# A change to a kernel

A Trainium2 kernel in raw Bass for eight cores. Each change is traced through the code before it is run; then its result is given, and at the end why.

## The inputs

From the reference program:

~~~python
D_MODEL = 1024
BATCH = 8
SEQ = 2048
DEPTH = 1
HEAD_DIM = 64
ATTN_GROUPS = ((128, 1), (512, 4), (2048, 16))
HEADS_PER_GROUP = 8
N_HEADS = HEADS_PER_GROUP * len(ATTN_GROUPS)
ATTN_WIDTH = N_HEADS * HEAD_DIM
ATTN_OUT = HEADS_PER_GROUP * HEAD_DIM
POOL_WINDOWS = (2, 4, 8, 16)
POOL_WIDTH = D_MODEL // 2
POOL_GROUP = POOL_WIDTH // len(POOL_WINDOWS)
D_FF = ((8 * D_MODEL // 3 + 255) // 256) * 256
ROPE_THETA = 10000.0
RMS_EPS = 1e-6
Q_BLOCK = 64
NEG_INF = -1e30
IN_SPLITS = (POOL_WIDTH, ATTN_WIDTH, ATTN_WIDTH, ATTN_WIDTH, D_MODEL, D_MODEL)
IN_WIDTH = sum(IN_SPLITS)
kernel_name = "hybrid_pool_dilated_attn_gated_encoder"
def setup_inputs(seed: int = 0) -> dict:
    key = jax.random.key(seed)
    ks = jax.random.split(key, 16)
    f32 = jnp.float32
    def w(k, shape, fan_in):
        return jax.random.normal(k, shape, f32) * (fan_in ** -0.5)
    def gain(k):
        return 1.0 + 0.05 * jax.random.normal(k, (DEPTH, D_MODEL), f32)
    return {
        "x": jax.random.normal(ks[0], (BATCH, SEQ, D_MODEL), f32),
        "norm_mix_pre": gain(ks[1]),
        "w_in": w(ks[2], (DEPTH, D_MODEL, IN_WIDTH), D_MODEL),
        "w_pool_grp": w(ks[3], (DEPTH, len(POOL_WINDOWS), POOL_GROUP, POOL_GROUP), POOL_GROUP),
        "pool_scale": 1.0 + 0.1 * jax.random.normal(ks[4], (DEPTH, POOL_WIDTH), f32),
        "w_pool_br": w(ks[5], (DEPTH, POOL_WIDTH, D_MODEL), POOL_WIDTH),
        "w_attn_br": w(ks[6], (DEPTH, ATTN_OUT, D_MODEL), ATTN_OUT),
        "w_out": w(ks[7], (DEPTH, D_MODEL, D_MODEL), D_MODEL),
        "norm_mix_post": gain(ks[8]),
        "norm_ffn_pre": gain(ks[9]),
        "w_ffn_gate": w(ks[10], (DEPTH, D_MODEL, D_FF), D_MODEL),
        "w_ffn_up": w(ks[11], (DEPTH, D_MODEL, D_FF), D_MODEL),
        "w_ffn_down": w(ks[12], (DEPTH, D_FF, D_MODEL), D_FF),
        "norm_ffn_post": gain(ks[13]),
    }
~~~

## The kernel

This version passes the check below. Parts that the changes do not touch are left out, as marked.

~~~python
import numpy as np
from contextlib import ExitStack
import concourse.bass as bass
import concourse.mybir as mybir
from concourse.bass_utils import run_bass_kernel_spmd
F32 = mybir.dt.float32
BF16 = mybir.dt.bfloat16
ALU = mybir.AluOpType
AF = mybir.ActivationFunctionType
S = 2048
D = 1024
NT = 16
DFF = 2816
NF = 22
EPS = 1e-6
POOL_R = (1, 2, 4, 8)
GROUP_DIL = (1, 4, 16)
ARENA_WORDS = 52900
_CACHE = {}
class Tracker:
    def __init__(self, nc, es):
        self.nc = nc
        self.es = es
        self.q = {e: [] for e in ("pe", "act", "dve", "pool", "sp")}
        self.sem = {}
        self.cnt = {}
        self.seen = {e: {} for e in self.q}
        self.lastw = {}
        self.readers = {}
        self.log = []
        for e in ("pe", "act", "dve", "pool"):
            self._mk(e)
    def _mk(self, name):
        self.sem[name] = self.es.enter_context(self.nc.semaphore(name))
        self.cnt[name] = 0
# ... lines 36 to 47 left out
    def _waits(self, eng, deps):
        need = {}
        for (s, v) in deps:
            if eng == "pe" and s == "pe":
                continue
            if s == "pe" and v > self.cnt["pe"]:
                raise AssertionError("wait on a future PE mark")
            if self.seen[eng].get(s, 0) < v:
                need[s] = max(need.get(s, 0), v)
        for s, v in need.items():
            self.seen[eng][s] = v
            sem = self.sem[s]
            self.log.append((eng, "wait", s, v))
            self.q[eng].append(lambda e, sem=sem, v=v: e.wait_ge(sem, v))
    def _record(self, tok, reads, writes):
        for r in reads:
            d = self.readers.setdefault(r, {})
            d[tok[0]] = max(d.get(tok[0], 0), tok[1])
        for w in writes:
            self.lastw[w] = tok
            self.readers[w] = {}
    def op(self, eng, fn, reads=(), writes=(), mark=True):
        psr = tuple(r for r in reads if isinstance(r, tuple) and r[0] == "ps")
        if psr:
            writes = tuple(writes) + psr
        self._waits(eng, self._deps(reads, writes))
        if mark:
            self.cnt[eng] += 1
            sem = self.sem[eng]
            self.q[eng].append(lambda e, fn=fn, sem=sem: fn(e).then_inc(sem, 1))
            tok = (eng, self.cnt[eng])
        else:
            self.q[eng].append(lambda e, fn=fn: fn(e))
            tok = (eng, self.cnt[eng] + 1)
        self.log.append((eng, "op", tok, mark))
        self._record(tok, reads, writes)
    def dma(self, qeng, key, fn, reads=(), writes=()):
        if key not in self.sem:
            self._mk(key)
        self._waits(qeng, self._deps(reads, writes))
        self.cnt[key] += 16
        sem = self.sem[key]
        self.q[qeng].append(lambda e, fn=fn, sem=sem: fn(e).then_inc(sem, 16))
        self.log.append((qeng, "dma", (key, self.cnt[key]), True))
        self._record((key, self.cnt[key]), reads, writes)
    def retoken(self, key, resources):
        for r in resources:
            self.lastw[r] = (key, self.cnt[key])
    def inherit(self, new, old):
        got = {}
        for o in old:
            t = self.lastw.get(o)
            for s, v in ([t] if t else []) + list(self.readers.get(o, {}).items()):
                got[s] = max(got.get(s, 0), v)
        for n in new:
            d = self.readers.setdefault(n, {})
            for s, v in got.items():
                d[s] = max(d.get(s, 0), v)
    def barrier(self):
        deps = [(s, c) for s, c in self.cnt.items() if c > 0]
        for eng in self.q:
            self._waits(eng, deps)
def build_program(dbg=None, stop_after=99):
    nc = bass.Bass("TRN2", target_bir_lowering=False)
    def din(name, shape):
        return nc.dram_tensor(name, list(shape), F32, kind="ExternalInput").ap()
# ... lines 114 to 121 left out
    w_fg = din("w_fg", (D, DFF))
    w_fu = din("w_fu", (D, DFF))
    w_fd = din("w_fd", (DFF, D))
# ... lines 125 to 129 left out
    y = nc.dram_tensor("y", [S, D], F32, kind="ExternalOutput").ap()
    mx_dram = nc.dram_tensor("mx_dram", [128, 8192], BF16, kind="Internal").ap()
    dbg_out = {}
    if dbg:
        for name, shape in dbg.items():
            dbg_out[name] = nc.dram_tensor("dbg_" + name, list(shape), F32, kind="ExternalOutput").ap()
    with ExitStack() as es:
        arena = es.enter_context(nc.sbuf_tensor("arena", [128, ARENA_WORDS], F32))
        ps = es.enter_context(nc.psum_tensor("ps", [128, 4096], F32))
        tk = Tracker(nc, es)
        _CACHE['tk'] = tk
        def f32v(off, n):
            return arena[:, off:off + n]
        def bfv(off, nwords):
            return arena[:, off:off + nwords].bitcast(BF16)
        def bank(k, n=1):
            return ps[:, k * 512:(k + n) * 512]
        def MM(out, lhsT, rhs, start=True, stop=True, reads=(), writes=(), mark=False, shared=False):
            if shared:
                tk.op("pe", lambda e: e.matmul(out, lhsT=lhsT, rhs=rhs, start=start, stop=stop, skip_group_check=True),
                      reads, writes, mark)
            else:
                tk.op("pe", lambda e: e.matmul(out, lhsT=lhsT, rhs=rhs, start=start, stop=stop), reads, writes, mark)
        def TR(out, in_, reads=(), writes=(), mark=False):
            tk.op("pe", lambda e: e.transpose(out, in_, ident), reads, writes, mark)
        def ACT(out, in_, func, reads=(), writes=(), scale=None, accum_out=None):
            kw = {}
            if scale is not None:
                kw["scale"] = scale
            if accum_out is not None:
                kw["accum_out"] = accum_out
            tk.op("act", lambda e: e.activation(out=out, in_=in_, func=func, **kw), reads, writes)
        def TT(out, in0, in1, op, reads=(), writes=(), eng="dve"):
            tk.op(eng, lambda e: e.tensor_tensor(out=out, in0=in0, in1=in1, op=op), reads, writes)
        def STT(out, in0, scalar, in1, op0, op1, reads=(), writes=()):
            tk.op("dve", lambda e: e.scalar_tensor_tensor(out=out, in0=in0, scalar=scalar, in1=in1, op0=op0, op1=op1),
                  reads, writes)
        def TS(out, in0, s1, s2, op0, op1=None, reads=(), writes=()):
            if op1 is None:
                tk.op("dve", lambda e: e.tensor_scalar(out=out, in0=in0, scalar1=s1, scalar2=None, op0=op0), reads, writes)
            else:
                tk.op("dve", lambda e: e.tensor_scalar(out=out, in0=in0, scalar1=s1, scalar2=s2, op0=op0, op1=op1),
                      reads, writes)
        def VCOPY(out, in_, reads=(), writes=()):
            tk.op("dve", lambda e: e.tensor_copy(out=out, in_=in_), reads, writes)
        def RCP(out, in_, reads=(), writes=()):
            tk.op("dve", lambda e: e.reciprocal(out=out, in_=in_), reads, writes)
        def MEMSET(out, val, reads=(), writes=()):
            tk.op("dve", lambda e: e.memset(out, val), reads, writes)
        def DMA(qeng, key, out, in_, reads=(), writes=()):
            tk.dma(qeng, key, lambda e: e.dma_start(out=out, in_=in_), reads, writes)
        dump_n = [0]
        def DUMP(name, src, res):
            if name in dbg_out:
                tk.barrier()
                dst = dbg_out[name]
                DMA("pool", "c0", dst, src, reads=res, writes=("dbg" + name,))
                tk.barrier()
        O_HT = 0
        O_C1 = 8192
        O_SM = 13312
        A = 13824
        hT = bfv(O_HT, 8192).rearrange("p (c t) -> p c t", c=8)
        smbf = bfv(O_SM, 352)
        rotR = smbf[:, 0:128]
        ident = smbf[:, 128:256]
        mask3 = smbf[:, 256:640]
        onesb = smbf[:, 640:704]
        psc = f32v(O_SM + 352, 4)
        stat = f32v(O_SM + 360, 128)
        O_V = A + 4096
        O_QK = A + 16384
        O_WR = A + 28672
        O_WV = A + 32768
        O_CS = A + 34816
        oattnT = bfv(A, 4096).rearrange("p (j t) -> p j t", j=4)
        mixedT = bfv(O_QK + 6144, 4096).rearrange("p (g t) -> p g t", g=4)
        stat_i = [0]
        epsb = stat[:, 120:121]
        MEMSET(epsb, EPS, writes=("epsb",))
        onesf = stat[:, 56:120]
        MEMSET(onesf, 1.0, writes=("onesf",))
        ACT(stat[:, 121:122], epsb, AF.Ln, reads=("epsb",), writes=("warm",))
        ACT(stat[:, 122:123], epsb, AF.Exp, reads=("epsb",), writes=("warm",))
        def rstd_act(src_ap, src_res, junk_ap, junk_res):
            k = stat_i[0] % 14
            stat_i[0] += 1
            st = stat[:, k * 4:(k + 1) * 4]
            r = ("stat", k)
            tk.op("pool", lambda e: e.memset(st[:, 0:1], 0.0), (), (r,))
            ACT(junk_ap, src_ap, AF.Square, reads=src_res + (r,), writes=junk_res + (r,), accum_out=st[:, 0:1])
            tk.op("act", lambda e: e.activation(out=st[:, 1:2], in_=st[:, 0:1], func=AF.Ln, bias=epsb, scale=1.0 / D),
                  (r, "epsb"), (r,))
            ACT(st[:, 2:3], st[:, 1:2], AF.Exp, reads=(r,), writes=(r,), scale=-0.5)
            return st[:, 2:3], r
        g0 = f32v(O_C1, 1024)
        Wu = bfv(O_WR + 2048, 2048).rearrange("p (c f) -> p c f", c=8)
        band = bfv(O_QK + 3072, 2304).rearrange("p (g v e t) -> p g v e t", g=4, v=3, e=3)
        icnt = f32v(O_QK + 10240, 1536).rearrange("p (g v t) -> p g v t", g=4, v=3)
        wgrp = bfv(O_QK + 5376, 256).rearrange("p (g d) -> p g d", g=4)
        DMA("pool", "c0", smbf, c_bf, writes=("smbf",))
        DMA("pool", "c0", band.rearrange("p g v e t -> p (g v e t)"), c_band, writes=("C1b",))
        tk.retoken("c0", ("smbf", "C1b"))
        def late_consts():
            DMA("sp", "c2", g0, gains[0:1, :].partition_broadcast(128), writes=("C1g",))
        def late_consts2():
            DMA("sp", "c1", psc, pscale, writes=("psc",))
            DMA("sp", "c1", f32v(O_QK + 10240, 1536), c_icnt, writes=("C1i",))
            tk.retoken("c1", ("psc", "C1i"))
        DMA("pool", "w6", Wu, w_in[:, 0:512].rearrange("(c p) f -> p c f", p=128), writes=("Wu",))
        DMA("pool", "w7", wgrp, w_pgrp.rearrange("(g c) d -> c g d", c=128), writes=("wgrp",))
        wring = [bfv(O_WR + i * 512, 512).rearrange("p (c f) -> p c f", c=8) for i in range(8)]
        Wv = [bfv(O_WV + i * 1024, 1024).rearrange("p (c f) -> p c f", c=8) for i in range(2)]
        units = [(jp, g) for jp in range(4) for g in range(3)]
        def issue_qk(u):
            jp, g = units[u]
            fc = g * 4 + jp
            for m, off in enumerate((512, 2048)):
                s_ = (u % 4) * 2 + m
                DMA("pool", "w%d" % s_, wring[s_],
                    w_in[:, off + fc * 128: off + (fc + 1) * 128].rearrange("(c p) f -> p c f", p=128),
                    writes=(("wr", s_),))
        def issue_v(w):
            half, g = divmod(w, 3)
            c0 = 3584 + g * 512 + half * 256
            DMA("pool", "v%d" % (w % 2), Wv[w % 2], w_in[:, c0:c0 + 256].rearrange("(c p) f -> p c f", p=128),
                writes=(("Wv", w % 2),))
        xring = [f32v(O_V + 3072 + i * 1024, 1024) for i in range(3)]
        hbf = [bfv(O_V + 10240 + i * 512, 512) for i in range(3)]
        gb = [0]
        def gbank():
            k = gb[0] % 8
            gb[0] += 1
            return k
        def to_featmajor(i, src_bf, src_res, dstT):
            k = gbank()
            pb = bank(k).bitcast(BF16).rearrange("p (c t) -> p c t", c=8)
            for c in range(8):
                TR(pb[:, c, :], src_bf[:, c * 128:(c + 1) * 128], reads=src_res + ("smbf",), writes=(("ps", k),),
                   mark=(c == 7))
            ACT(dstT[:, :, i * 128:(i + 1) * 128], pb, AF.Copy, reads=(("ps", k),), writes=(("hT", i),))
        u_tok = bfv(A, 4096).rearrange("p (i f) -> p i f", i=16)
        p1st = {}
        def p1_s1(i):
            sl = i % 3
            DMA("sp", "x%d" % sl, xring[sl], x[i * 128:(i + 1) * 128, :], writes=(("xr", sl),))
            hb = hbf[i % 3]
            p1st[i] = rstd_act(xring[sl], (("xr", sl),), hb, (("hbf", i % 3),))
        def p1_s2(i):
            sl = i % 3
            hb = hbf[i % 3]
            rs, rr = p1st.pop(i)
            STT(hb, xring[sl], rs, g0, ALU.mult, ALU.mult, reads=(("xr", sl), rr, "C1g"), writes=(("hbf", i % 3),))
        def p1_s3(i):
            hb = hbf[i % 3]
            k = i % 4
            pb = bank(k).bitcast(BF16).rearrange("p (c t) -> p c t", c=8)
            for c in range(8):
                TR(pb[:, c, :], hb[:, c * 128:(c + 1) * 128], reads=(("hbf", i % 3), "smbf"), writes=(("ps", k),),
                   mark=(c == 7))
        def p1_s4(i):
            k = i % 4
            pb = bank(k).bitcast(BF16).rearrange("p (c t) -> p c t", c=8)
            if i % 2 == 0:
                ACT(hT[:, :, i * 128:(i + 1) * 128], pb, AF.Copy, reads=(("ps", k),), writes=(("hT", i),))
            else:
                VCOPY(hT[:, :, i * 128:(i + 1) * 128], pb, reads=(("ps", k),), writes=(("hT", i),))
        def p1_s5(i):
            k = 4 + i % 4
            for c in range(8):
                MM(bank(k), hT[:, c, i * 128:(i + 1) * 128], Wu[:, c, :], start=(c == 0), stop=(c == 7),
                   reads=(("hT", i), "Wu"), writes=(("ps", k),), mark=(c == 7))
        def p1_s6(i):
            k = 4 + i % 4
            VCOPY(u_tok[:, i, :], bank(k), reads=(("ps", k),), writes=(("u", i),))
# ... lines 305 to 312 left out
        HT_ALL = tuple(("hT", i) for i in range(NT))
        DUMP("hT", hT[:, 0, :], HT_ALL)
        def _rest():
# ... lines 316 to 319 left out
            PT = [bfv(O_C1 + 3072 + i * 256, 256) for i in range(6)]
            cosT = f32v(O_CS, 2048)
            sinT = f32v(O_CS + 2048, 2048)
            QT = [bfv(O_QK + s_ * 3072, 1024) for s_ in range(4)]
            KT = [[bfv(O_QK + s_ * 3072 + 1024 + h_ * 1024, 1024) for h_ in range(2)] for s_ in range(4)]
# ... lines 325 to 335 left out
            def vones(s_):
                tk.op("pool", lambda e, o_=Vn[s_][:, :, :, 64:128]: e.memset(o_, 1.0), (), (("Vone", s_), "pms"))
            def kzero(s_):
                for h_ in range(2):
                    z = slice(64 - 64 * h_, 128 - 64 * h_)
                    tk.op("pool", lambda e, o_=KT[s_][h_][z, :]: e.memset(o_, 0.0), (), (("Kz", s_), "pms"))
# ... lines 342 to 351 left out
            gring = wring
            def issue_gates(dc):
                for i_, off in enumerate((5120, 6144)):
                    s_ = (2 * dc + i_) % 8
                    DMA("pool", "w%d" % s_, gring[s_],
                        w_in[:, off + dc * 128: off + (dc + 1) * 128].rearrange("(c p) f -> p c f", p=128),
                        writes=(("wr", s_),))
            clock = [0.0]
            def flush_R(lag=0.0):
                while pendR and pendR[0][5] + lag <= clock[0]:
                    k, q_, outs, res, _, _ = pendR.pop(0)
                    MM(bank(k), rotR, qs[q_], start=False, stop=True, reads=(("qs", q_), "smbf"), writes=(("ps", k),),
                       mark=True, shared=True)
                    for dst, src in outs:
                        ACT(dst, src, AF.Copy, reads=(("ps", k), ("Kz", res[1])), writes=(res,))
            def pbank():
                k = pbanks[0][pb_i[0] % len(pbanks[0])]
                pb_i[0] += 1
                while any(p_[0] == k for p_ in pendR):
                    clock[0] = max(clock[0], pendR[0][5])
                    flush_R()
                return k
# ... lines 374 to 437 left out
            def u_steps(u):
                return [lambda m=m, tb=tb: qk_step(u, m, tb) for m in range(2) for tb in range(4)]
            def w_steps(w):
                return [lambda n2=n2: v_step(w, n2) for n2 in range(8)]
            HOLD = {0: 2, 1: 1}
            made = {}
            def need(key, i):
                while made.get(key, 0) < 8:
                    assert run(1.0, lambda: pick(i))
            RLAG = 11.0
# ... lines 448 to 487 left out
            def pool_grp(g, tb):
                k = pool_bank()
                MM(bank(k), wgrp[:, g, :], grpT[:, g, tb * 512:(tb + 1) * 512],
                   reads=tuple(("grp", g, 4 * tb + j) for j in range(4)) + ("wgrp",), writes=(("ps", k),), mark=True)
                TS(mixedT[:, g, tb * 512:(tb + 1) * 512], bank(k), psc[:, g:g + 1], None, ALU.mult,
                   reads=(("ps", k), "psc"), writes=(("mixT", g, tb),))
            pl_i = [0]
            def pool_bank():
                k = pl_i[0] % 2
                pl_i[0] += 1
                return k
# ... lines 499 to 509 left out
            MIX_ALL = tuple(("mixT", g, tb) for g in range(4) for tb in range(4))
# ... lines 511 to 523 left out
            def qwin(g, n):
                if g == 0:
                    return min(max(8 * n - 4, 0), 112)
                return min(max(32 * (n % 4) - 16, 0), 64)
# ... lines 528 to 534 left out
            NG = len(groups)
# ... lines 536 to 538 left out
            def emit_S(i):
# ... lines 540 to 543 left out
                W = 512 // len(tl)
# ... lines 545 to 573 left out
            dn_i = [0]
            def emit_norm(jp, hh, c):
                orow = slice(64 * hh, 64 * hh + 64)
                drow = slice(64 - 64 * hh, 128 - 64 * hh)
# ... lines 578 to 586 left out
            def emit_PV(i):
# ... lines 588 to 592 left out
                W = 512 // len(tl)
# ... lines 594 to 615 left out
            jobs = []
            def add(steps, rel, due):
                for n_, s_ in enumerate(steps):
                    jobs.append([rel, due, len(jobs), s_])
# ... lines 620 to 630 left out
            def pick(i):
                av = [j_ for j_ in todo if j_[0] <= i]
                if not av:
                    return None
                todo.remove(av[0])
                return av[0][3]
            NSG = 14
# ... lines 638 to 641 left out
            def gslot(n):
                return n if n < NSG else (n - NSG) % 8
            def g_step(n, act):
                dc, tb, i_ = gseq[n]
                s_ = (2 * dc + i_) % 8
                if n == 0:
                    assert all(j_[1] == 1000 for j_ in todo)
                    tk.inherit(tuple(("sg", q_) for q_ in range(8)), ("cs",))
                    tk.inherit(tuple(("sg", q_) for q_ in range(8, NSG)), tuple(("V", 2, n2) for n2 in range(8)))
                k = pbank()
                for c in range(8):
                    MM(bank(k), gring[s_][:, c, :], hT[:, c, tb * 512:(tb + 1) * 512], start=(c == 0), stop=(c == 7),
                       reads=(("wr", s_),) + HT_ALL[4 * tb:4 * tb + 4], writes=(("ps", k),), mark=(c == 7))
                    if c < 7:
                        yield 1.0
                if not act:
                    raw.add(n)
                ACT(sg[gslot(n)], bank(k), AF.Sigmoid if act else AF.Copy, reads=(("ps", k),), writes=(("sg", gslot(n)),))
                g_done[0] = n + 1
                yield 1.0
# ... lines 662 to 666 left out
            def pace(i):
                if i < 14:
                    return 18.4
                best = 1e9
                if i >= NG:
                    return 2.0
                for r in [r_ for r_ in rels if r_ > i] + [NG]:
                    best = min(best, 8.0 * sum(1 for j_ in todo if j_[0] < r) / (r - i))
                return max(best, 2.0)
# ... lines 676 to 683 left out
            for i in range(NG + 1):
                if i + 1 < NG and len(sbanks) > 1:
                    emit_S(i + 1)
                goal = clock[0] + pace(i)
                while clock[0] < goal or (todo and todo[0][1] < i):
                    if not run(min(1.0, max(goal - clock[0], 0.5)), lambda: pick(i)):
                        break
                if cur[0] is None and not todo:
                    clock[0] = goal + 10.0
                    flush_R()
                    sbanks = [4, 5, 6]
                if i + 1 < NG and (len(sbanks) == 1 or i + 1 not in live):
                    emit_S(i + 1)
                for q_ in pv_at.get(i, ()):
                    emit_PV(q_)
                if i == 148:
                    tk.inherit(tuple(("mx2", g) for g in range(3)), tuple(("QK", 1, m, tb) for m in range(2) for tb in range(4)))
                    for g in range(3):
                        DMA("sp", "mx%d" % g, mixedT2[:, g, :], mx_dram[:, g * 2048:(g + 1) * 2048], reads=("mxd",),
                            writes=(("mx2", g),))
                if i == 156:
                    tk.inherit((("mx2", 3),), tuple(("QK", 2, m, tb) for m in range(2) for tb in range(4)))
                    DMA("sp", "mx3", mixedT2[:, 3, :], mx_dram[:, 6144:8192], reads=("mxd",), writes=(("mx2", 3),))
                if i == 122:
                    tk.inherit(("Wpb",), (("Wv", 0), ("Wv", 1)))
                    DMA("pool", "w8", Wpb, w_pbr.rearrange("(g c) d -> c g d", c=128), writes=("Wpb",))
                    tk.inherit(("Wab",), tuple(("QK", 0, m, tb) for m in range(2) for tb in range(4)))
                    DMA("pool", "w9", Wab, w_abr.rearrange("(j p) d -> p j d", p=128), writes=("Wab",))
            DUMP("oattnT", oattnT[0:64, 0, :], (("oat", 0, 0),))
            yield
            msumT = bfv(O_V, 8192).rearrange("p (c t) -> p c t", c=8)
            Wout = bfv(O_V + 8192, 4096).rearrange("p (c d) -> p c d", c=8)
            tt_ = [f32v(O_QK + 7168 + i * 512, 512) for i in range(4)]
            v_old = tuple(("V", s_, n2) for s_ in range(4) for n2 in range(8)) + tuple(("Vone", s_) for s_ in range(4))
            tk.inherit(tuple(("ms", dc, tb) for dc in range(8) for tb in range(4)), v_old)
            tk.inherit(tuple(("tt", i) for i in range(4)), tuple(("QK", 2, m, tb) for m in range(2) for tb in range(4)))
            tk.inherit(tuple(("C1g", j) for j in range(3)),
                       ("C1m",) + tuple(("qs", i) for i in range(3)) + tuple(("den", i) for i in range(2)) +
                       tuple(("PT", i) for i in range(6)))
            for j in range(3):
                DMA("sp", "c1", f32v(O_C1 + j * 1024, 1024), gains[j + 1:j + 2, :].partition_broadcast(128), writes=(("C1g", j),))
            tk.retoken("c1", tuple(("C1g", j) for j in range(3)))
            pbanks[0] = [4, 5, 6, 7]
            ab_i = [0]
            LOOK = 4
            clock[0] += 100.0
            while cur[0] is not None:
                run(8.0, lambda: None)
            for idx in range(32):
                dc, tb = divmod(idx, 4)
                if tb == 0:
                    if dc == 2:
                        sx = tuple(("sg", n) for n in range(8, NSG))
                        tk.inherit(("Wout",), v_old + sx)
                        tk.inherit(tuple(("ms", q_, r_) for q_ in (6, 7) for r_ in range(4)), sx)
                        DMA("pool", "w10", Wout, w_out.rearrange("(c p) d -> p c d", p=128), writes=("Wout",))
                    if dc >= 1 and dc + 3 < 8:
                        issue_gates(dc + 3)
                tsl = slice(tb * 512, (tb + 1) * 512)
                while g_done[0] < min(2 * idx + 2 + LOOK, 64):
                    for _ in g_step(g_done[0], True):
                        pass
                kA, kB = [2 * (ab_i[0] % 2), 2 * (ab_i[0] % 2) + 1]
                ab_i[0] += 1
                for j in range(4):
                    MM(bank(kB), Wab[:, j, dc * 128:(dc + 1) * 128], oattnT[:, j, tsl], start=(j == 0),
                       stop=(j == 3), reads=("Wab", ("oat", j, 0), ("oat", j, 1)), writes=(("ps", kB),),
                       mark=(j == 3))
                for g in range(4):
                    MM(bank(kA), Wpb[:, g, dc * 128:(dc + 1) * 128], mixedT2[:, g, tsl], start=(g == 0), stop=(g == 3),
                       reads=("Wpb", ("mx2", g)), writes=(("ps", kA),), mark=(g == 3))
                for o_, kk in ((0, kA), (1, kB)):
                    n = 2 * idx + o_
                    s_ = gslot(n)
                    t_ = n % 4
                    if n in raw:
                        ACT(sg[s_], sg[s_], AF.Sigmoid, reads=(("sg", s_),), writes=(("sg", s_),))
                    TT(tt_[t_], bank(kk), sg[s_], ALU.mult, reads=(("ps", kk), ("sg", s_)), writes=(("tt", t_),))
                TT(msumT[:, dc, tsl], tt_[(2 * idx) % 4], tt_[(2 * idx + 1) % 4], ALU.add,
                   reads=(("tt", (2 * idx) % 4), ("tt", (2 * idx + 1) % 4)), writes=(("ms", dc, tb),))
            DUMP("msumT", msumT[:, 0, :], tuple(("ms", 0, tb) for tb in range(4)))
            yield
            tk.barrier()
            xring2 = [f32v(A + i * 1024, 1024) for i in range(3)]
            tileA = [f32v(A + 16384 + i * 1024, 1024) for i in range(2)]
            tileB = [f32v(A + 22528 + i * 1024, 1024) for i in range(4)]
            hbf2 = [bfv(A + 18432 + i * 512, 512) for i in range(3)]
            g1 = f32v(O_C1, 1024)
            g2 = f32v(O_C1 + 1024, 1024)
            g3 = f32v(O_C1 + 2048, 1024)
            h2T = hT
            big_i = [0]
            tl_i = [0]
            p4 = {}
            def p4_s1(i):
                sl = i % 3
                DMA("sp", "x%d" % sl, xring2[sl], x[i * 128:(i + 1) * 128, :], writes=(("xr", sl),))
                kb = (i % 3) * 2
                for half in range(2):
                    for c in range(8):
                        MM(bank(kb + half), msumT[:, c, i * 128:(i + 1) * 128], Wout[:, c, half * 512:(half + 1) * 512],
                           start=(c == 0), stop=(c == 7), reads=(("ms", c, i // 4), "Wout"),
                           writes=(("ps", kb + half),), mark=(c == 7))
                ta = i % 2
                pres = (("ps", kb), ("ps", kb + 1))
                rs, rr = rstd_act(bank(kb, 2), pres, tileA[ta], (("tA", ta),))
                p4[i] = dict(rs=rs, rr=rr, kb=kb, ta=ta, tb=i % 4, sl=sl)
            def p4_s2(i):
                d_ = p4[i]
                kb, ta, tb_, sl = d_["kb"], d_["ta"], d_["tb"], d_["sl"]
                pres = (("ps", kb), ("ps", kb + 1))
                STT(tileA[ta], bank(kb, 2), d_["rs"], g1, ALU.mult, ALU.mult, reads=pres + (d_["rr"], ("C1g", 0)),
                    writes=(("tA", ta),))
                TT(tileB[tb_], tileA[ta], xring2[sl], ALU.add, reads=(("tA", ta), ("xr", sl)), writes=(("tB", tb_),))
                DMA("sp", "ys%d" % (i % 4), y[i * 128:(i + 1) * 128, :], tileB[tb_], reads=(("tB", tb_),),
                    writes=(("y", i),))
            def p4_s3(i):
                d_ = p4[i]
                tb_ = d_["tb"]
                hb = hbf2[i % 3]
                d_["rs2"], d_["rr2"] = rstd_act(tileB[tb_], (("tB", tb_),), hb, (("hbf", i % 3),))
            def p4_s4(i):
                d_ = p4[i]
                tb_ = d_["tb"]
                hb = hbf2[i % 3]
                STT(hb, tileB[tb_], d_["rs2"], g2, ALU.mult, ALU.mult, reads=(("tB", tb_), d_["rr2"], ("C1g", 1)),
                    writes=(("hbf", i % 3),))
            def p4_s5(i):
                hb = hbf2[i % 3]
                k = 6 + i % 2
                pb = bank(k).bitcast(BF16).rearrange("p (c t) -> p c t", c=8)
                for c in range(8):
                    TR(pb[:, c, :], hb[:, c * 128:(c + 1) * 128], reads=(("hbf", i % 3), "smbf"), writes=(("ps", k),),
                       mark=(c == 7))
            def p4_s6(i):
                p4.pop(i)
                k = 6 + i % 2
                pb = bank(k).bitcast(BF16).rearrange("p (c t) -> p c t", c=8)
                if i % 4 == 3:
                    VCOPY(h2T[:, :, i * 128:(i + 1) * 128], pb, reads=(("ps", k),), writes=(("hT", i),))
                else:
                    ACT(h2T[:, :, i * 128:(i + 1) * 128], pb, AF.Copy, reads=(("ps", k),), writes=(("hT", i),))
            for t in range(NT + 5):
                for stg, fn in enumerate((p4_s1, p4_s2, p4_s3, p4_s4, p4_s5, p4_s6)):
                    if 0 <= t - stg < NT:
                        fn(t - stg)
            fpre = [bfv(O_C1 + 3072 + i * 512, 512).rearrange("p (c f) -> p c f", c=8) for i in range(4)]
            for f in range(2):
                for i_, wsrc in enumerate((w_fg, w_fu)):
                    DMA("pool", "w%d" % (2 * f + i_), fpre[2 * f + i_],
                        wsrc[:, f * 128:(f + 1) * 128].rearrange("(c p) f -> p c f", p=128),
                        writes=(("fr", 6 + 2 * f + i_),))
            DUMP("h2T", h2T[:, 0, :], HT_ALL)
            yield
            tk.barrier()
            hidT = bfv(A + 0, 22528).rearrange("p (f t) -> p f t", f=NF)
            fring = [bfv(A + 22528 + i * 512, 512).rearrange("p (c f) -> p c f", c=8) for i in range(6)] + fpre
            sring = [f32v(A + 26624 + i * 512, 512) for i in range(2)]
            Wd = bfv(A + 27648, 11264).rearrange("p (f d) -> p f d", f=NF)
            fs_i = [0]
            sr_i = [0]
            for f in range(NF):
                if f == 2:
                    DMA("pool", "w7", Wd, w_fd.rearrange("(f p) d -> p f d", p=128), writes=("Wd",))
                fsl = []
                for i_, wsrc in enumerate((w_fg, w_fu)):
                    if f < 2:
                        fsl.append(6 + 2 * f + i_)
                        continue
                    s_ = fs_i[0] % 6
                    fs_i[0] += 1
                    DMA("pool", "w%d" % s_, fring[s_],
                        wsrc[:, f * 128:(f + 1) * 128].rearrange("(c p) f -> p c f", p=128), writes=(("fr", s_),))
                    fsl.append(s_)
                for tb in range(4):
                    tsl = slice(tb * 512, (tb + 1) * 512)
                    kA, kB = gbank(), gbank()
                    for kk, s_ in ((kA, fsl[0]), (kB, fsl[1])):
                        for c in range(8):
                            MM(bank(kk), fring[s_][:, c, :], h2T[:, c, tsl], start=(c == 0), stop=(c == 7),
                               reads=(("fr", s_),) + HT_ALL[4 * tb:4 * tb + 4], writes=(("ps", kk),), mark=(c == 7))
                    s0 = sr_i[0] % 2
                    sr_i[0] += 1
                    ACT(sring[s0], bank(kA), AF.Silu, reads=(("ps", kA),), writes=(("sr", s0),))
                    TT(hidT[:, f, tsl], bank(kB), sring[s0], ALU.mult, reads=(("ps", kB), ("sr", s0)), writes=(("hid", f, tb),))
            DUMP("hidT", hidT[:, 0, :], tuple(("hid", 0, tb) for tb in range(4)))
            yield
            tk.barrier()
            xring3 = [f32v(O_HT + i * 1024, 1024) for i in range(3)]
            tile3 = [f32v(O_HT + 3072 + i * 1024, 1024) for i in range(4)]
            p5 = {}
            def p5_s1(i):
                sl = i % 3
                DMA("sp", "x%d" % sl, xring3[sl], y[i * 128:(i + 1) * 128, :], reads=(("y", i),), writes=(("xr", sl),))
                kb = (i % 4) * 2
                for half in range(2):
                    for f in range(NF):
                        MM(bank(kb + half), hidT[:, f, i * 128:(i + 1) * 128], Wd[:, f, half * 512:(half + 1) * 512],
                           start=(f == 0), stop=(f == NF - 1), reads=(("hid", f, i // 4), "Wd"),
                           writes=(("ps", kb + half),), mark=(f == NF - 1))
                ta = (2 * i) % 4
                pres = (("ps", kb), ("ps", kb + 1))
                rs, rr = rstd_act(bank(kb, 2), pres, tile3[ta], (("tile", ta),))
                p5[i] = dict(rs=rs, rr=rr, kb=kb, ta=ta, tb=(2 * i + 1) % 4, sl=sl)
            def p5_s2(i):
                d_ = p5.pop(i)
                kb, ta, tb_, sl = d_["kb"], d_["ta"], d_["tb"], d_["sl"]
                pres = (("ps", kb), ("ps", kb + 1))
                STT(tile3[ta], bank(kb, 2), d_["rs"], g3, ALU.mult, ALU.mult, reads=pres + (d_["rr"], ("C1g", 2)),
                    writes=(("tile", ta),))
                TT(tile3[tb_], tile3[ta], xring3[sl], ALU.add, reads=(("tile", ta), ("xr", sl)), writes=(("tile", tb_),))
                DMA("sp", "ys%d" % (i % 2), y[i * 128:(i + 1) * 128, :], tile3[tb_], reads=(("tile", tb_),),
                    writes=(("y", i),))
            for t in range(NT + 1):
                if t < NT:
                    p5_s1(t)
                if t >= 1:
                    p5_s2(t - 1)
            yield
        _g = _rest()
        _n = 1
        while _n < stop_after:
            try:
# ... lines 907 to 909 left out
            _n += 1
        tk.barrier()
        block = es.enter_context(nc.Block())
        @block.tensor
        def _(e):
            for f_ in tk.q["pe"]:
                f_(e)
        @block.scalar
        def _(e):
            for f_ in tk.q["act"]:
                f_(e)
        @block.vector
        def _(e):
            for f_ in tk.q["dve"]:
                f_(e)
        @block.gpsimd
        def _(e):
            for f_ in tk.q["pool"]:
                f_(e)
        @block.sync
        def _(e):
            for f_ in tk.q["sp"]:
                f_(e)
    return nc
def _constants():
    f32 = np.float32
# ... lines 936 to 951 left out
    i_ = np.arange(128)[:, None]
# ... lines 953 to 960 left out
    for g, r in enumerate(POOL_R):
        for v, i in enumerate((0, 1, NT - 1)):
            T = 128 * i + np.arange(128)
# ... lines 964 to 974 left out
    def m0(off):
        return (np.abs(ii - (16 * (a16 + off) + 4 * b4 + c4)) <= 64).astype(f32).reshape(128, 256)
    def m1(off):
        a64 = np.arange(64)[None, None, :]
        return (np.abs(ii[:, 0] - (4 * (a64 + off) + b4[:, 0].reshape(1, 4, 1))) <= 64).astype(f32).reshape(128, 256)
    m2 = (np.abs(i_ - c_) <= 64).astype(f32)
    c_mask = np.concatenate([m0(0), m0(-4), m0(-4), m0(-8), m1(0), m1(-16), m1(-16), m1(-32), m2, m2, m2, m2], axis=1)
    return dict(c_cs=c_cs, c_bf=c_bf.astype(f32), c_band=band.reshape(128, -1), c_icnt=icnt.reshape(128, -1),
                c_mask=c_mask.astype(f32))
def _get_nc():
    if "nc" not in _CACHE:
        _CACHE["nc"] = build_program()
    return _CACHE["nc"]
# ... lines 988 to 999 left out
        w_fg=f(inputs["w_ffn_gate"][0]),
        w_fu=f(inputs["w_ffn_up"][0]),
        w_fd=f(inputs["w_ffn_down"][0]),
# ... lines 1003 to 1012 left out
def kernel(**inputs):
    nc = _get_nc()
    in_maps = make_in_maps(inputs, 8)
    res = run_bass_kernel_spmd(nc, in_maps, core_ids=list(range(8)))
    out = np.stack([np.asarray(r["y"], dtype=np.float32) for r in res.results], axis=0)
    return out
~~~

## The check

Each version is built for the chip and then run in the instruction-level simulator with its race detector on. The run must end, and the outputs must be finite and agree with the reference within bounds. A version can fail by a data race, a semaphore race, a deadlock, NaN or inf, wrong values, a read of memory that it has not written, or a refusal by the build. The simulator fills memory that was never written with NaN and refuses most reads of bytes that still belong to an earlier tile. The race detector takes semaphore waits and drains, with what follows from them, as order. Queue order serves between TensorE's matmuls and transposes, except in the row-tile case below; on another engine it does not order a compute instruction's write after an earlier compute instruction's read, whatever the distance. It also counts as data races, when nothing orders them, two engines on one PSUM bank and 32-partition quadrant, reads included; two matmuls from different row tiles of one tiling mode into one bank and quadrant; and two Pool instructions in which different Q7 cores both read or both write the same 16 partitions, the cores being counted from each operand's start partition. A wait on an engine's compute instruction covers its earlier compute instructions. Most reads of SBUF or PSUM bytes last written under another tensor's name are refused, padding included.

## Change 1, to the kernel above

~~~diff
--- before.py
+++ after.py
@@ -217,10 +217,10 @@
             st = stat[:, k * 4:(k + 1) * 4]
             r = ("stat", k)
             tk.op("pool", lambda e: e.memset(st[:, 0:1], 0.0), (), (r,))
-            ACT(junk_ap, src_ap, AF.Square, reads=src_res + (r,), writes=junk_res + (r,), accum_out=st[:, 0:1])
-            tk.op("act", lambda e: e.activation(out=st[:, 1:2], in_=st[:, 0:1], func=AF.Ln, bias=epsb, scale=1.0 / D),
-                  (r, "epsb"), (r,))
-            ACT(st[:, 2:3], st[:, 1:2], AF.Exp, reads=(r,), writes=(r,), scale=-0.5)
+            ACT(junk_ap, src_ap, AF.Square, reads=src_res + (r,), writes=junk_res + (r,), scale=1.0 / 32.0,
+                accum_out=st[:, 0:1])
+            tk.op("pool", lambda e: e.tensor_scalar(out=st[:, 2:3], in0=st[:, 0:1], scalar1=EPS, scalar2=-0.5, op0=ALU.add,
+                                                    op1=ALU.pow), (r,), (r,))
             return st[:, 2:3], r
         g0 = f32v(O_C1, 1024)
         Wu = bfv(O_WR + 2048, 2048).rearrange("p (c f) -> p c f", c=8)
@@ -725,6 +725,13 @@
             tk.retoken("c1", tuple(("C1g", j) for j in range(3)))
             pbanks[0] = [4, 5, 6, 7]
             ab_i = [0]
+            fring = [bfv(o_, 512).rearrange("p (c f) -> p c f", c=8)
+                     for o_ in [A + 25600 + i * 512 for i in range(6)] + [A + 18432, A + 18944]]
+            def issue_ffn(f):
+                for i_, wsrc in enumerate((w_fg, w_fu)):
+                    s_ = (2 * f + i_) % 8
+                    DMA("pool", "f%d" % s_, fring[s_],
+                        wsrc[:, f * 128:(f + 1) * 128].rearrange("(c p) f -> p c f", p=128), writes=(("fr", s_),))
             LOOK = 4
             clock[0] += 100.0
             while cur[0] is not None:
@@ -739,6 +746,11 @@
                         DMA("pool", "w10", Wout, w_out.rearrange("(c p) d -> p c d", p=128), writes=("Wout",))
                     if dc >= 1 and dc + 3 < 8:
                         issue_gates(dc + 3)
+                    if dc == 4:
+                        tk.inherit(tuple(("fr", i) for i in range(6)),
+                                   tuple(("QK", 3, m, tb_) for m in range(2) for tb_ in range(4)))
+                    if dc >= 4:
+                        issue_ffn(dc - 4)
                 tsl = slice(tb * 512, (tb + 1) * 512)
                 while g_done[0] < min(2 * idx + 2 + LOOK, 64):
                     for _ in g_step(g_done[0], True):
@@ -763,22 +775,32 @@
                    reads=(("tt", (2 * idx) % 4), ("tt", (2 * idx + 1) % 4)), writes=(("ms", dc, tb),))
             DUMP("msumT", msumT[:, 0, :], tuple(("ms", 0, tb) for tb in range(4)))
             yield
-            tk.barrier()
-            xring2 = [f32v(A + i * 1024, 1024) for i in range(3)]
-            tileA = [f32v(A + 16384 + i * 1024, 1024) for i in range(2)]
-            tileB = [f32v(A + 22528 + i * 1024, 1024) for i in range(4)]
-            hbf2 = [bfv(A + 18432 + i * 512, 512) for i in range(3)]
+            O_OP = A + 28672
+            xring2 = [f32v(O_OP + i * 1024, 1024) for i in range(3)]
+            tileA = [f32v(O_OP + 3072 + i * 1024, 1024) for i in range(2)]
+            tileB = [f32v(O_OP + 5120 + i * 1024, 1024) for i in range(4)]
+            hbf2 = [bfv(O_OP + 9216 + i * 512, 512) for i in range(2)]
             g1 = f32v(O_C1, 1024)
             g2 = f32v(O_C1 + 1024, 1024)
             g3 = f32v(O_C1 + 2048, 1024)
             h2T = hT
-            big_i = [0]
-            tl_i = [0]
+            op_old = tuple(("wr", i) for i in range(8)) + ("Wpb",) + tuple(("sg", i) for i in range(8))
+            tk.inherit(tuple(("xr", i) for i in range(3)) + tuple(("tA", i) for i in range(2)) +
+                       tuple(("tB", i) for i in range(4)) + tuple(("hbf", i) for i in range(2)), op_old)
+            hid_off = ([A + f * 1024 for f in range(4)] + [A + 16384, A + 17408] + [A + 19456 + f * 1024 for f in range(6)] +
+                       [O_OP + f * 1024 for f in range(10)])
+            hid = [bfv(o_, 1024) for o_ in hid_off]
+            sring = [f32v(O_C1 + 3072 + i * 512, 512) for i in range(4)]
+            Wd = bfv(A + 4096, 11264).rearrange("p (f d) -> p f d", f=NF)
+            tk.inherit(tuple(("hid", f, tb) for f in range(4) for tb in range(4)),
+                       tuple(("oat", j, hh) for j in range(4) for hh in range(2)))
+            tk.inherit(tuple(("hid", f, tb) for f in range(4, 12) for tb in range(4)),
+                       ("Wab",) + tuple(("mx2", g) for g in range(4)) + tuple(("tt", i) for i in range(4)))
+            tk.inherit(tuple(("sr", i) for i in range(4)), ("C1m",) + tuple(("PT", i) for i in range(6)))
             p4 = {}
             def p4_s1(i):
                 sl = i % 3
-                DMA("sp", "x%d" % sl, xring2[sl], x[i * 128:(i + 1) * 128, :], writes=(("xr", sl),))
-                kb = (i % 3) * 2
+                kb = (i % 2) * 2
                 for half in range(2):
                     for c in range(8):
                         MM(bank(kb + half), msumT[:, c, i * 128:(i + 1) * 128], Wout[:, c, half * 512:(half + 1) * 512],
@@ -788,6 +810,8 @@
                 pres = (("ps", kb), ("ps", kb + 1))
                 rs, rr = rstd_act(bank(kb, 2), pres, tileA[ta], (("tA", ta),))
                 p4[i] = dict(rs=rs, rr=rr, kb=kb, ta=ta, tb=i % 4, sl=sl)
+            def p4_x(i):
+                DMA("sp", "x%d" % (i % 3), xring2[i % 3], x[i * 128:(i + 1) * 128, :], writes=(("xr", i % 3),))
             def p4_s2(i):
                 d_ = p4[i]
                 kb, ta, tb_, sl = d_["kb"], d_["ta"], d_["tb"], d_["sl"]
@@ -797,103 +821,113 @@
                 TT(tileB[tb_], tileA[ta], xring2[sl], ALU.add, reads=(("tA", ta), ("xr", sl)), writes=(("tB", tb_),))
                 DMA("sp", "ys%d" % (i % 4), y[i * 128:(i + 1) * 128, :], tileB[tb_], reads=(("tB", tb_),),
                     writes=(("y", i),))
+                if i + 3 < NT:
+                    p4_x(i + 3)
             def p4_s3(i):
                 d_ = p4[i]
                 tb_ = d_["tb"]
-                hb = hbf2[i % 3]
-                d_["rs2"], d_["rr2"] = rstd_act(tileB[tb_], (("tB", tb_),), hb, (("hbf", i % 3),))
+                d_["rs2"], d_["rr2"] = rstd_act(tileB[tb_], (("tB", tb_),), hbf2[i % 2], (("hbf", i % 2),))
             def p4_s4(i):
                 d_ = p4[i]
                 tb_ = d_["tb"]
-                hb = hbf2[i % 3]
-                STT(hb, tileB[tb_], d_["rs2"], g2, ALU.mult, ALU.mult, reads=(("tB", tb_), d_["rr2"], ("C1g", 1)),
-                    writes=(("hbf", i % 3),))
+                STT(hbf2[i % 2], tileB[tb_], d_["rs2"], g2, ALU.mult, ALU.mult, reads=(("tB", tb_), d_["rr2"], ("C1g", 1)),
+                    writes=(("hbf", i % 2),))
             def p4_s5(i):
-                hb = hbf2[i % 3]
-                k = 6 + i % 2
+                hb = hbf2[i % 2]
+                k = 4 + i % 2
                 pb = bank(k).bitcast(BF16).rearrange("p (c t) -> p c t", c=8)
                 for c in range(8):
-                    TR(pb[:, c, :], hb[:, c * 128:(c + 1) * 128], reads=(("hbf", i % 3), "smbf"), writes=(("ps", k),),
+                    TR(pb[:, c, :], hb[:, c * 128:(c + 1) * 128], reads=(("hbf", i % 2), "smbf"), writes=(("ps", k),),
                        mark=(c == 7))
             def p4_s6(i):
                 p4.pop(i)
-                k = 6 + i % 2
+                k = 4 + i % 2
                 pb = bank(k).bitcast(BF16).rearrange("p (c t) -> p c t", c=8)
-                if i % 4 == 3:
-                    VCOPY(h2T[:, :, i * 128:(i + 1) * 128], pb, reads=(("ps", k),), writes=(("hT", i),))
-                else:
-                    ACT(h2T[:, :, i * 128:(i + 1) * 128], pb, AF.Copy, reads=(("ps", k),), writes=(("hT", i),))
+                ACT(h2T[:, :, i * 128:(i + 1) * 128], pb, AF.Copy, reads=(("ps", k),), writes=(("hT", i),))
+            sr_i = [0]
+            fb_i = [0]
+            fbanks = [[6, 7]]
+            def fbank():
+                k = fbanks[0][fb_i[0] % len(fbanks[0])]
+                fb_i[0] += 1
+                return k
+            def ffn(f, tb):
+                tsl = slice(tb * 512, (tb + 1) * 512)
+                kA, kB = fbank(), fbank()
+                for kk, i_ in ((kA, 0), (kB, 1)):
+                    s_ = (2 * f + i_) % 8
+                    for c in range(8):
+                        MM(bank(kk), fring[s_][:, c, :], h2T[:, c, tsl], start=(c == 0), stop=(c == 7),
+                           reads=(("fr", s_),) + HT_ALL[4 * tb:4 * tb + 4], writes=(("ps", kk),), mark=(c == 7))
+                s0 = sr_i[0] % 4
+                sr_i[0] += 1
+                ACT(sring[s0], bank(kA), AF.Silu, reads=(("ps", kA),), writes=(("sr", s0),))
+                TT(hid[f][:, tsl], bank(kB), sring[s0], ALU.mult, reads=(("ps", kB), ("sr", s0)), writes=(("hid", f, tb),))
+            for i in range(3):
+                p4_x(i)
+            early = [(f, tb) for tb in range(4) for f in range(4)]
             for t in range(NT + 5):
                 for stg, fn in enumerate((p4_s1, p4_s2, p4_s3, p4_s4, p4_s5, p4_s6)):
                     if 0 <= t - stg < NT:
                         fn(t - stg)
-            fpre = [bfv(O_C1 + 3072 + i * 512, 512).rearrange("p (c f) -> p c f", c=8) for i in range(4)]
-            for f in range(2):
-                for i_, wsrc in enumerate((w_fg, w_fu)):
-                    DMA("pool", "w%d" % (2 * f + i_), fpre[2 * f + i_],
-                        wsrc[:, f * 128:(f + 1) * 128].rearrange("(c p) f -> p c f", p=128),
-                        writes=(("fr", 6 + 2 * f + i_),))
+                if early and t >= 8 + 4 * early[0][1]:
+                    ffn(*early.pop(0))
             DUMP("h2T", h2T[:, 0, :], HT_ALL)
             yield
-            tk.barrier()
-            hidT = bfv(A + 0, 22528).rearrange("p (f t) -> p f t", f=NF)
-            fring = [bfv(A + 22528 + i * 512, 512).rearrange("p (c f) -> p c f", c=8) for i in range(6)] + fpre
-            sring = [f32v(A + 26624 + i * 512, 512) for i in range(2)]
-            Wd = bfv(A + 27648, 11264).rearrange("p (f d) -> p f d", f=NF)
-            fs_i = [0]
-            sr_i = [0]
-            for f in range(NF):
-                if f == 2:
-                    DMA("pool", "w7", Wd, w_fd.rearrange("(f p) d -> p f d", p=128), writes=("Wd",))
-                fsl = []
-                for i_, wsrc in enumerate((w_fg, w_fu)):
-                    if f < 2:
-                        fsl.append(6 + 2 * f + i_)
-                        continue
-                    s_ = fs_i[0] % 6
-                    fs_i[0] += 1
-                    DMA("pool", "w%d" % s_, fring[s_],
-                        wsrc[:, f * 128:(f + 1) * 128].rearrange("(c p) f -> p c f", p=128), writes=(("fr", s_),))
-                    fsl.append(s_)
+            tk.inherit(("Wd",), ("Wout",) + tuple(("ms", dc, tb) for dc in range(8) for tb in range(4)))
+            tk.inherit(tuple(("hid", f, tb) for f in range(12, NF) for tb in range(4)),
+                       tuple(("xr", i) for i in range(3)) + tuple(("tA", i) for i in range(2)) +
+                       tuple(("tB", i) for i in range(4)) + tuple(("hbf", i) for i in range(2)))
+            fbanks[0] = list(range(8))
+            fb_i[0] = 0
+            for f_ in early:
+                ffn(*f_)
+            for f in range(4, 8):
+                issue_ffn(f)
+            wd_src = w_fd.rearrange("(f p) d -> p f d", p=128)
+            for f in range(4, NF):
+                if f < 15:
+                    q_ = 2 * (f - 4)
+                    DMA("pool", "wd", Wd[:, q_:q_ + 2, :], wd_src[:, q_:q_ + 2, :], writes=(("Wdp", f),),
+                        reads=("Wdz",))
+                if f == 14:
+                    tk.retoken("wd", ("Wd",))
                 for tb in range(4):
-                    tsl = slice(tb * 512, (tb + 1) * 512)
-                    kA, kB = gbank(), gbank()
-                    for kk, s_ in ((kA, fsl[0]), (kB, fsl[1])):
-                        for c in range(8):
-                            MM(bank(kk), fring[s_][:, c, :], h2T[:, c, tsl], start=(c == 0), stop=(c == 7),
-                               reads=(("fr", s_),) + HT_ALL[4 * tb:4 * tb + 4], writes=(("ps", kk),), mark=(c == 7))
-                    s0 = sr_i[0] % 2
-                    sr_i[0] += 1
-                    ACT(sring[s0], bank(kA), AF.Silu, reads=(("ps", kA),), writes=(("sr", s0),))
-                    TT(hidT[:, f, tsl], bank(kB), sring[s0], ALU.mult, reads=(("ps", kB), ("sr", s0)), writes=(("hid", f, tb),))
-            DUMP("hidT", hidT[:, 0, :], tuple(("hid", 0, tb) for tb in range(4)))
+                    ffn(f, tb)
+                if f + 4 < NF:
+                    issue_ffn(f + 4)
             yield
-            tk.barrier()
-            xring3 = [f32v(O_HT + i * 1024, 1024) for i in range(3)]
-            tile3 = [f32v(O_HT + 3072 + i * 1024, 1024) for i in range(4)]
+            xring3 = [f32v(O_HT + i * 1024, 1024) for i in range(4)]
+            tile3 = [f32v(O_HT + 4096 + i * 1024, 1024) for i in range(4)]
+            tk.inherit(tuple(("xr3", i) for i in range(4)) + tuple(("tile", i) for i in range(4)), HT_ALL)
             p5 = {}
+            def p5_x(i):
+                DMA("sp", "z%d" % (i % 4), xring3[i % 4], y[i * 128:(i + 1) * 128, :], reads=(("y", i),),
+                    writes=(("xr3", i % 4),))
             def p5_s1(i):
-                sl = i % 3
-                DMA("sp", "x%d" % sl, xring3[sl], y[i * 128:(i + 1) * 128, :], reads=(("y", i),), writes=(("xr", sl),))
                 kb = (i % 4) * 2
                 for half in range(2):
                     for f in range(NF):
-                        MM(bank(kb + half), hidT[:, f, i * 128:(i + 1) * 128], Wd[:, f, half * 512:(half + 1) * 512],
+                        MM(bank(kb + half), hid[f][:, i * 128:(i + 1) * 128], Wd[:, f, half * 512:(half + 1) * 512],
                            start=(f == 0), stop=(f == NF - 1), reads=(("hid", f, i // 4), "Wd"),
                            writes=(("ps", kb + half),), mark=(f == NF - 1))
                 ta = (2 * i) % 4
                 pres = (("ps", kb), ("ps", kb + 1))
                 rs, rr = rstd_act(bank(kb, 2), pres, tile3[ta], (("tile", ta),))
-                p5[i] = dict(rs=rs, rr=rr, kb=kb, ta=ta, tb=(2 * i + 1) % 4, sl=sl)
+                p5[i] = dict(rs=rs, rr=rr, kb=kb, ta=ta, tb=(2 * i + 1) % 4)
             def p5_s2(i):
                 d_ = p5.pop(i)
-                kb, ta, tb_, sl = d_["kb"], d_["ta"], d_["tb"], d_["sl"]
+                kb, ta, tb_ = d_["kb"], d_["ta"], d_["tb"]
                 pres = (("ps", kb), ("ps", kb + 1))
                 STT(tile3[ta], bank(kb, 2), d_["rs"], g3, ALU.mult, ALU.mult, reads=pres + (d_["rr"], ("C1g", 2)),
                     writes=(("tile", ta),))
-                TT(tile3[tb_], tile3[ta], xring3[sl], ALU.add, reads=(("tile", ta), ("xr", sl)), writes=(("tile", tb_),))
+                TT(tile3[tb_], tile3[ta], xring3[i % 4], ALU.add, reads=(("tile", ta), ("xr3", i % 4)), writes=(("tile", tb_),))
                 DMA("sp", "ys%d" % (i % 2), y[i * 128:(i + 1) * 128, :], tile3[tb_], reads=(("tile", tb_),),
                     writes=(("y", i),))
+                if i + 4 < NT:
+                    p5_x(i + 4)
+            for i in range(4):
+                p5_x(i)
             for t in range(NT + 1):
                 if t < NT:
                     p5_s1(t)
~~~

### Trace

1. The hunks, in order.
 - `rstd_act`: Square gets `scale=1.0 / 32.0`. Ln and Exp give way to one Pool `tensor_scalar` (add EPS, pow -0.5) into `st[:, 2:3]`.
 - Gate phase: `fring` has eight slots, at A+25600..A+28672 and A+18432..A+19456. `issue_ffn` uses new semaphores f0..f7. An inherit covers `("fr", 0..5)` only.
 - Before phase 4 the barrier goes. `xring2`, `tileA`, `tileB` and `hbf2` move to O_OP = A+28672, with `hbf2` cut to 2 slots. `hid` becomes 22 pieces, `sring` 4 slots, and Wd moves to A+4096. Inherits replace the barrier.
 - Phase 4: x loads move to `p4_x`; banks 0-3 serve the projection, 4-5 the transposes, 6-7 the early FFN. `hbf` is indexed `i % 2`.
 - FFN: `ffn(f, tb)` is partly interleaved with phase 4. Wd loads in 11 parts on "wd", and that barrier goes.
 - Phase 5: the barrier goes; `xring3` has 4 slots on z0..z3, loaded by `p5_x`.

2. `rstd_act` arithmetic. The sum of (x/32)^2 is the sum of x^2 over 1024, which is the mean since D = 1024. Adding EPS and raising to -0.5 gives the same rstd as Ln/Exp. Operands are SBUF [128,1], so the Trainium skill's rule that GpSimd cannot touch PSUM is kept. Whether Pool implements pow, the Trainium skill does not say. Ordering: the pow op takes `(r,), (r,)`, so Pool waits on the ACT token of Square, and the STT readers list `rr`, so DVE waits on Pool. Every wait names an op emitted earlier, so no cycle arises.

3. `fring` slots 0..5: QK slot 3 spans O_QK+9216 = A+25600 to A+28672, an exact match with the inherit. Slots 6 and 7, A+18432..19456, are `KT[0][1]`, and no inherit names them. Could the DMA of `issue_ffn(3)` overtake S matmuls reading that K half? At `i == 122` the Pool queue already waited for all `("QK", 0, m, tb)` accesses before the `w9` load of Wab, which overwrites the same unit's QT. `issue_ffn(3)` sits later on the Pool queue, so that wait orders it too.

4. O_OP region. `xring2` A+28672..31744, `tileA` to 33792, `tileB` to 37888, `hbf2` to 38912. The old owners are the `wr` ring (28672..32768), Wpb after Wv (32768..34816) and sg 0..7 (34816..38912). `op_old` names all three, so the removed barrier is covered here. The end, 13824+38912 = 52736 words, lies below 52900.

5. `hid` pieces. Pieces 0..3 lie on oattnT and inherit `oat`. Pieces 4 and 5 lie on Wab (A+16384..18432). Pieces 6..11 cover A+19456..25600, which is mx2 then `tt`; both are named. Pieces 12..21 cover O_OP to O_OP+10240, which is xr, tA, tB and hbf; the second inherit names all of these, including the ys DMA readers of tileB.

6. `sring` spans O_C1+3072..5120 and ends at O_SM. It inherits C1m and PT. Exact places of qs and den are left out, but attention writes `oat` afterwards, PE reads `oat`, and ACT's Silu waits on later PE marks; that chain covers their accesses if any lie there.

7. Wd parts. The DMA writes `("Wdp", f)` and reads "Wdz", while the inherit is on "Wd". Does anything then hold the load until msumT and Wout have been read? `issue_ffn(4)` precedes it on the Pool queue and waits for the readers of fr 0 and 1, the last of which is `ffn(0, 3)`. That item is index 12 of `early`, popped at t = 20, after the last `p4_s1(15)` at t = 15. MATMULs complete in program order by the Trainium skill's TensorE page, so the PE mark covers the reads. The readers' wait is the full count: f = 4..14 gives 11 parts, 176, and `retoken` runs after the last part. Closed by `issue_ffn(f)` for f in 4..7.

8. Phase 4 pipeline, hand-run. The stage line is `fn(t - stg)`, so at step t the order is s1(t), s2(t-1), s3(t-2), s4(t-3), s5(t-4), s6(t-5). The question: do two `hbf2` slots suffice between s3 and s5?
 - t = 2: s3(0) writes Square output to slot 0.
 - t = 3: s3(1) writes slot 1; s4(0) writes the normalised tile 0 into slot 0.
 - t = 4: s3(2) runs first, and `rstd_act(tileB[tb_], ..., hbf2[i % 2], ...)` writes Square of tile 2 into slot 0. s4(1) then fills slot 1. Only then does s5(0) transpose slot 0.

 So s5(0) reads squares of tile 2, and the normalised tile 0 is gone before any reader was recorded.

9. Does the tracker or another line prevent this? `writes=("hbf", i % 2)` makes s3(2) wait for s4(0), the last writer; s5(0) then waits for ACT's token from s3(2). The accesses are fully ordered, in the wrong sequence, so no race arises. The old `i % 3` gave slots 2, 1, 0 for s3(2), s4(1), s5(0), all distinct.

10. Middle and last trips. At t = 10, s3(8) overwrites slot 0 before s5(6) reads it. At t = 17, s3(15) overwrites slot 1 before s5(13). At t = 18 s3(16) does not exist, so s5(14) is right, and s5(15) at t = 19 likewise. Tiles 0..13 receive (value/32)^2 of a tile two further on: finite, nonnegative, of order 0.001, where normalised values of order 1 belong.

11. Size of the effect. h2T for 14 of 16 token tiles feeds gate and up. The resulting down output is rescaled by the post norm in phase 5, so its FFN contribution to y is of order one but unrelated to the right one. The squares are finite, and EPS keeps the norm finite even if the down output is very small, so no NaN is expected.

12. Phase 5 and the semaphores. `xring3` and `tile3` fill O_HT's 8192 words and inherit HT_ALL. z loads read `("y", i)` and wait on its ys token. ys0's value 64 from `y[12]` is awaited by DVE through the tB readers before hid 12..21 are written, so the phase 5 reuse of ys0 is ordered. Slot i%4 of xr3 reloads after its TT. No conflict found.

13. Weighing. The pow operand on Pool is a small uncertainty at build, and the uninherited fr 6 and 7 and the Wdp names close through Pool queue waits. The `hbf2` overwrite is certain on every schedule, since emission order alone decides it. The forecast is a run that ends without races and returns finite but wrong outputs.

Verdict before the run: it gives wrong values (chance of passing: 3 in 100).

### Result

The version was refused by the build.

~~~text
AssertionError: tensor_scalar on nc.gpsimd: op0=add and op1=pow must each be one of bypass, add, subtract, mult, max, min, is_equal, is_gt, is_ge, is_le, is_lt, the Pool engine's TENSOR_SCALAR op set (neuron-cc: NCC_IXCG966 "Instruction engine check failed (Pool)"; a bit-vector op pair is a Vector-engine-only form there, NCC_IBIR766). not_equal and the bit-vector ops run on nc.vector.tensor_scalar; divide, pow, mod and abs_max on neither engine's tensor_scalar
  line 959, in build_program: @block.gpsimd
  line 962, in _: f_(e)
  line 77, in <lambda>: self.q[eng].append(lambda e, fn=fn, sem=sem: fn(e).then_inc(sem, 1))
  line 222, in <lambda>: tk.op("pool", lambda e: e.tensor_scalar(out=st[:, 2:3], in0=st[:, 0:1], scalar1=EPS, scalar2=-0.5, op0=ALU.add,
~~~

## Trying a fix

The message refuses `tensor_scalar` on `nc.gpsimd` with op0=add and op1=pow: pow is absent from the Pool set that it lists, and it says that neither engine's `tensor_scalar` has it. Its last frame, line 222, is the new `tk.op("pool", ...)` in `rstd_act`. The repair needs an inverse square root without `pow` in a `tensor_scalar`. ACT's Ln and Exp supply it: Square with `scale=1.0 / 32.0` already accumulates the mean, so Ln takes scale 1.0 and `epsb` as its bias. The refusal hid the fault of steps 8 to 10: `s3(2)` squares into `hbf2` slot 0 before `s5(0)` reads it. A third 512-word slot would end at 13824+28672+10752 = 53248, beyond 52900. The junk squares go to `tileA[i % 2]` instead, which at that point holds only the junk of `s1(i + 2)`.

~~~diff
--- before.py
+++ after.py
@@ -220,6 +220,7 @@
             ACT(junk_ap, src_ap, AF.Square, reads=src_res + (r,), writes=junk_res + (r,), scale=1.0 / 32.0,
                 accum_out=st[:, 0:1])
-            tk.op("pool", lambda e: e.tensor_scalar(out=st[:, 2:3], in0=st[:, 0:1], scalar1=EPS, scalar2=-0.5, op0=ALU.add,
-                                                    op1=ALU.pow), (r,), (r,))
+            tk.op("act", lambda e: e.activation(out=st[:, 1:2], in_=st[:, 0:1], func=AF.Ln, bias=epsb, scale=1.0),
+                  (r, "epsb"), (r,))
+            ACT(st[:, 2:3], st[:, 1:2], AF.Exp, reads=(r,), writes=(r,), scale=-0.5)
             return st[:, 2:3], r
         g0 = f32v(O_C1, 1024)
@@ -827,5 +828,5 @@
                 d_ = p4[i]
                 tb_ = d_["tb"]
-                d_["rs2"], d_["rr2"] = rstd_act(tileB[tb_], (("tB", tb_),), hbf2[i % 2], (("hbf", i % 2),))
+                d_["rs2"], d_["rr2"] = rstd_act(tileB[tb_], (("tB", tb_),), tileA[i % 2], (("tA", i % 2),))
             def p4_s4(i):
                 d_ = p4[i]
~~~

Ln and Exp are forms the passing kernel already built, and the sum is scaled once. `hbf2` is now written only by `s4`: slot 0 at t = 3 and t = 5, with `s5(0)` at t = 4 between them. `s2(i + 2)` overwrites the junk in `tileA` under the tracked `("tA", ...)` key, and no space is added. The remaining risk is a race or a stale overlap behind the removed barriers, above all at `sring`, Wd or `fring` 6 and 7. Chance of passing: 85 in 100.

The patched version passed the check.

The pass confirms that the patched version builds and that its outputs agree within bounds; it was not run on a chip. The patch cures the refusal but gives up the finish of the norm on Pool. The `tileA` hunk was not run alone. "holds only the junk of `s1(i + 2)`" fails for i = 14 and 15: there the slot holds `s2(i)`'s result, already consumed, and no `s2(i + 2)` follows to overwrite the junk. Against the `hbf2` overwrite, running `p4_s5` before `p4_s3` within each step would serve too by the code.

## Why change 1 failed

The rule that decides the refusal comes from the message alone: a Pool `tensor_scalar` takes only the ops of its listed set. Before the change the Ln and Exp activations gave the inverse square root, and Pool did only a memset in `rstd_act`.

For the `hbf2` overwrite the code gives the rule: a slot may be written again only after its last reader is emitted, since the tracker orders accesses as emitted. `i % 3` kept that distance.

On a chip. The build refuses this version, so no program exists and nothing reaches a chip.

The trace in hindsight. Step 2 left the deciding question open. It checked the arithmetic, the SBUF operands and the ordering of the new instruction, but not whether Pool takes `pow`, and then went on as if the instruction were accepted. Step 13 reduced it to "a small uncertainty at build". The printed code shows `op1=ALU.pow` newly given to `nc.gpsimd`, where the other printed Pool compute ops are memsets. With the op set that the message gives, this line alone decides, before any slot is traced.

Step 13 also ranked badly: a value fault can be met only after the build has accepted every op. Its forecast of a run that ends with finite but wrong outputs, and the verdict drawn from it, were therefore false.

Step 11 is wrong on the size of the effect. Squares of order 0.002 make gate and up of order 0.003 and the down output of order 1e-5, whose mean square lies far below EPS = 1e-6. The post norm then cannot bring the FFN contribution to order one: it would be nearly absent, so y would still be wrong by an amount of order one.

Steps 8 to 10 hold by the code. No run shows that overwrite by itself, since the patched version mends it together with the refusal. Its pass agrees with the orderings that steps 3 to 7 and 12 found behind the removed barriers.

To carry over. Where a change gives an engine a new op, such as `pow` in a Pool `tensor_scalar`, check that op against the engine's instruction set first. An unconfirmed op is an open build risk that comes before any fault in data order.
